# A change to a kernel

A Trainium2 kernel in Tile for eight cores. Each change is traced through the code before it is run; then its result is given, and at the end why.

## The inputs

From the reference program:

~~~python
D_MODEL = 1024
BATCH = 1
SEQ = 512
DEPTH = 2
GRID_W = 64
CTX_LEN = 256
EPS = 1e-6
DA_HEADS = 4
DA_HEAD_DIM = 64
DA_V_DIM = 2 * DA_HEAD_DIM
DA_WIDTH = DA_HEADS * 2 * DA_HEAD_DIM
ROPE_AXIS_DIM = DA_HEAD_DIM // 2
ROPE_THETA = 10000.0
Q_BLOCK = 128
CM_CHUNK = 128
CM_GROUPS = 4
CM_WIDTH = 512
CM_GROUP_W = CM_WIDTH // CM_GROUPS
FN_GROUPS = 4
FN_WIDTH = 512
FN_GROUP_W = FN_WIDTH // FN_GROUPS
N_BRANCH = 3
BRANCH_W = 512
SPLIT_POINTS = [DA_WIDTH, 2 * DA_WIDTH, 3 * DA_WIDTH, 3 * DA_WIDTH + CM_WIDTH,
                3 * DA_WIDTH + 2 * CM_WIDTH, 3 * DA_WIDTH + 2 * CM_WIDTH + FN_WIDTH]
IN_COLS = SPLIT_POINTS[-1] + N_BRANCH * D_MODEL
PEER_HEADS = 8
PEER_KEYS = 128
PEER_EXPERTS = PEER_KEYS * PEER_KEYS
PEER_QDIM = 256
PEER_HALF = PEER_QDIM // 2
PEER_TOPK = 16
PEER_TOKEN_BLOCK = 128
kernel_name = 'hybrid_diffattn_chunkmlp_fourier_peer_dit'
F32 = jnp.float32
_drawn_inputs = setup_float32
def setup_float32(seed: int = 0) -> dict:
    key = jax.random.key(0)
    ks = jax.random.split(key, 23)
    def nrm(k, shape, scale):
        return jax.random.normal(k, shape, F32) * scale
    D = D_MODEL
    return {
        'x': nrm(ks[0], (BATCH, SEQ, D), 1.0),
        'c': nrm(ks[1], (BATCH, D), 1.0),
        'ctx': nrm(ks[2], (BATCH, CTX_LEN, D), 1.0),
        'c_ctx': nrm(ks[3], (D,), 1.0),
        'w_ada': nrm(ks[4], (DEPTH, D, 6 * D), 0.5 * D ** -0.5),
        'b_ada': nrm(ks[5], (DEPTH, 6 * D), 0.02),
        'norm1_g': 1.0 + nrm(ks[6], (DEPTH, D), 0.02),
        'norm2_g': 1.0 + nrm(ks[7], (DEPTH, D), 0.02),
        'w_in': nrm(ks[8], (DEPTH, D, IN_COLS), D ** -0.5),
        'b_gate': nrm(ks[9], (DEPTH, N_BRANCH * D), 0.02),
        'q_norm_g': 1.0 + nrm(ks[10], (DEPTH, DA_HEAD_DIM), 0.02),
        'k_norm_g': 1.0 + nrm(ks[11], (DEPTH, DA_HEAD_DIM), 0.02),
        'lam_params': nrm(ks[12], (DEPTH, 4, DA_HEAD_DIM), 0.1),
        'subln_g': 1.0 + nrm(ks[13], (DEPTH, DA_V_DIM), 0.02),
        'cm_ln_g': 1.0 + nrm(ks[14], (DEPTH, CM_WIDTH), 0.02),
        'cm_w_s': nrm(ks[15], (DEPTH, CM_GROUPS, CM_CHUNK, CM_CHUNK), CM_CHUNK ** -0.5),
        'cm_b_s': 1.0 + nrm(ks[16], (DEPTH, CM_GROUPS, CM_CHUNK), 0.02),
        'w_branch': nrm(ks[17], (DEPTH, N_BRANCH, BRANCH_W, D), BRANCH_W ** -0.5),
        'w_out': nrm(ks[18], (DEPTH, D, D), D ** -0.5),
        'peer_w_q': nrm(ks[19], (DEPTH, D, PEER_HEADS * PEER_QDIM), D ** -0.5),
        'peer_sub_keys': nrm(ks[20], (DEPTH, PEER_HEADS, 2, PEER_KEYS, PEER_HALF), PEER_HALF ** -0.5),
        'peer_u': nrm(ks[21], (DEPTH, PEER_EXPERTS, D), D ** -0.5),
        'peer_v': nrm(ks[22], (DEPTH, PEER_EXPERTS, D), PEER_HEADS ** -0.5),
    }
def setup_float32(seed=0):
    import zlib
    import numpy as np
    out = dict(_drawn_inputs(seed))
    spreads = {}
    factors = {'norm1_g': 5.229,
     'norm2_g': 29.254,
     'b_gate': 8.0,
     'q_norm_g': 8.0,
     'k_norm_g': 8.0,
     'lam_params': 7.072,
     'subln_g': 64.0,
     'cm_ln_g': 8.0,
     'cm_b_s': 8.0}
    for name, (base, spread) in spreads.items():
        noise = np.random.default_rng([zlib.crc32(name.encode()), seed]).standard_normal(out[name].shape)
        drawn = base * np.exp(spread * noise) if base else spread * noise
        out[name] = jnp.asarray(drawn.astype(out[name].dtype))
    for name, factor in factors.items():
        out[name] = (out[name] * factor).astype(out[name].dtype)
    return out
def setup_inputs():
    return {k: jnp.asarray(v).astype(jnp.bfloat16) for k, v in setup_float32(0).items()}
~~~

## The kernel

This version passes the check below. Parts that the changes do not touch are left out, as marked.

~~~python
import math
import numpy as np
import concourse.bass as bass
import concourse.tile as tile
from concourse import mybir
from concourse.kernels.custom_comms.mesh import (
    tile_mesh_allgather_device,
    tile_mesh_alltoall_device,
)
F32 = mybir.dt.float32
F16 = mybir.dt.float16
BF = mybir.dt.bfloat16
U16 = mybir.dt.uint16
I32 = mybir.dt.int32
AF = mybir.ActivationFunctionType
OP = mybir.AluOpType
AX = mybir.AxisListType
ET = mybir.EngineType
ALL = {ET.SP, ET.PE, ET.Activation, ET.DVE, ET.Pool}
GROUPS = [list(range(8))]
EPS = 1e-6
PSUM = bass.MemoryType.PSUM
MESH = ("core_a", "core_b", "hbm")
def input_shard_spec():
    return {
        "w_ada": (None, None, MESH),
        "b_ada": (None, MESH),
        "cm_w_s": (None, ("core_a", "core_b"), None, None),
        "cm_b_s": (None, ("core_a", "core_b"), None),
        "peer_w_q": (None, None, MESH),
        "peer_sub_keys": (None, MESH, None, None, None),
        "peer_u": (None, MESH, None),
        "peer_v": (None, MESH, None),
    }
def _tables():
    t = {}
    t["ident"] = np.eye(128)
    t["iota"] = np.tile(np.arange(128.0), (128, 1))
# ... lines 39 to 44 left out
    def lay(x):
        x = x.reshape(4, 128, 1, 64).transpose(1, 0, 2, 3)
        return np.repeat(x, 2, 2).reshape(128, 512)
    t["cos"], t["sin"] = lay(cos), lay(sin)
    def dft(n):
        a = 2 * np.pi * ((np.arange(n)[:, None] * np.arange(n)[None, :]) % n) / n
        return np.cos(a) / math.sqrt(n), np.sin(a) / math.sqrt(n)
# ... lines 52 to 59 left out
def kernel(tc, ins, outs):
    _body(tc, ins, outs[0])
def _body(tc, ins, out, dbg=None):
    nc = tc.nc
    V, A, P, T, S = nc.vector, nc.scalar, nc.gpsimd, nc.tensor, nc.sync
    tabs = {k: nc.inline_tensor(v, name="tab_" + k) for k, v in _tables().items()}
    I = {k: v[tuple(slice(None) for _ in v.shape)] for k, v in ins.items()}
    TB = {k: v[tuple(slice(None) for _ in v.shape)] for k, v in tabs.items()}
    O = out[tuple(slice(None) for _ in out.shape)]
    pid = S.partition_id()
    def dump(name, ap):
        if dbg is not None and name in dbg:
            d = dbg[name]
            S.dma_start(d[tuple(slice(None) for _ in d.shape)], ap)
    def ag(o, i, pat):
        tile_mesh_allgather_device(tc, o, i, pat, replica_groups=GROUPS)
    def a2a(o, i, pat, **sizes):
        tile_mesh_alltoall_device(tc, o, i, pat, sizes=sizes or None, replica_groups=GROUPS)
    import contextlib
    with contextlib.ExitStack() as st:
        cp = st.enter_context(tc.tile_pool(name="const", bufs=1))
        wp = st.enter_context(tc.tile_pool(name="wts", bufs=1))
        pp = st.enter_context(tc.tile_pool(name="ps", bufs=8, space=PSUM))
        dp = st.enter_context(tc.tile_pool(name="dr", bufs=1, space=bass.MemoryType.DRAM))
        def ps(dt=F32):
            return pp.tile([128, 512 if dt == F32 else 1024], dt, name="ps", tag="ps", bufs=5)
        def psg(dt=F32):
            return pp.tile([128, 512 if dt == F32 else 1024], dt, name="pg", tag="pg", bufs=3)
        def const(name, shape, dt=F32, src=None, eng=None):
            t_ = cp.tile(shape, dt, name=name)
            if src is not None:
                (eng or S).dma_start(t_[:], src)
            return t_
        def rstd_of(ss, dim, npart, w, pool, nm):
            t_ = pool.tile([128, w], F32, name=nm + "_m", tag=nm + "_m")
            r_ = pool.tile([128, w], F32, name=nm + "_r", tag=nm + "_r")
            h_ = pool.tile([128, w], F32, name=nm + "_h", tag=nm + "_h")
            q_ = pool.tile([128, w], F32, name=nm + "_q", tag=nm + "_q")
# ... lines 98 to 107 left out
        def rstd_pool(ss, dim, r0, r1, w, pool, nm):
            t_ = pool.tile([128, w], F32, name=nm + "_m", tag=nm + "_m")
            r_ = pool.tile([128, w], F32, name=nm + "_r", tag=nm + "_r")
            V.tensor_scalar(t_[r0:r1], ss, 1.0 / dim, EPS, OP.mult, OP.add)
            P.tensor_tensor(r_[r0:r1], t_[r0:r1], mhalf[r0:r1, :w], OP.pow)
            return r_
        def norm_rows(pool, r0, r1, nm):
            xs = pool.tile([96, 1024], F32, name="xs", tag=nm + "xs")
            s2 = pool.tile([96, 2], F32, name="s2", tag=nm + "s2")
            for d2 in range(2):
                sl = slice(d2 * 512, d2 * 512 + 512)
                A.activation(xs[r0:r1, sl], xo[r0:r1, sl], AF.Square, accum_out=s2[r0:r1, d2:d2 + 1])
            V.tensor_add(s2[r0:r1, 0:1], s2[r0:r1, 0:1], s2[r0:r1, 1:2])
            r_ = rstd_pool(s2[r0:r1, 0:1], 1024, r0, r1, 1, pool, nm)
            A.activation(xs[r0:r1, 0:512], xo[r0:r1, 0:512], AF.Copy, scale=r_[r0:r1])
            V.tensor_scalar(xs[r0:r1, 512:1024], xo[r0:r1, 512:1024], r_[r0:r1], None, OP.mult)
            return xs
        def rows_T(xs, r0, r1):
            nr = r1 - r0
            pvs = []
            for g0 in (0, 4):
                pt = ps()
                pv = pt[:].rearrange("p (g c) -> p g c", g=4)[:, :, :nr]
                for g in range(4):
                    T.transpose(pv[:, g], xs[r0:r1, (g0 + g) * 128:(g0 + g) * 128 + 128], ident[r0:r1, r0:r1])
                pvs.append(pv)
            return pvs
        def modulate_rows(pool, l, r0, r1, pvs, aff, j, nm):
            nr = r1 - r0
            h32 = pool.tile([128, 8, nr], F32, name="h32", tag=nm + "h32")
# ... lines 138 to 147 left out
        def modulate_ctx(l, h32, pvs, aff, j):
            for g0, pv in zip((0, 4), pvs):
                for g in range(4):
                    A.activation(h32[:, g0 + g, 64:96], pv[:, g, 64:96], AF.Identity, scale=aff[l][:, g0 + g, 1:2], bias=modv[:, l, j][:, g0 + g, 1:2])
        def send_pair(pool, hv, dst, nm):
            hl = pool.tile([128, 2, 8, 32], F16, name="hl", tag=nm + "hl", bufs=2)
            A.copy(hl[:, 0], hv)
            V.tensor_sub(hl[:, 1], hv, hl[:, 0])
            ag(dst.rearrange("p r z k c -> p r (z k c)"), hl[:].rearrange("p z k c -> p (z k c)"), "R p f -> S p R f")
        def send_rows(pool, l, r0, r1, xs, aff, j, dst, nm, mid=None):
            pvs = rows_T(xs, r0, r1)
            if mid is not None:
                mid()
            h32 = modulate_rows(pool, l, r0, r1, pvs, aff, j, nm)
            for i, p in enumerate(range(r0 // 32, r1 // 32)):
                if p == 2 and r0 < 64:
                    modulate_ctx(l, h32, pvs, aff, j)
                send_pair(pool, h32[:, :, i * 32:i * 32 + 32], dst[p], nm)
        halls = {}
        def pieces(key, npair):
            if key not in halls:
                hx = wp.tile([128, 3, 4096], F16, name="hx", tag="hx")
                halls[key] = [hx[:, p].rearrange("p (r z k c) -> p r z k c", r=8, z=2, k=8) for p in range(npair)]
            return halls[key]
        def wi_parts(l, wi, parts):
            W = I["w_in"][l].rearrange("(k p) c -> p k c", p=128)
            for o_, src_, n_ in ((0, pid * 64, 64), (64, pid * 64 + 512, 64), (128, (pid // 2) * 128 + 1024, 128),
                                 (256, pid * 64 + 1536, 64), (320, pid * 64 + 2048, 64), (384, pid * 64 + 2560, 64),
                                 (448, pid * 128 + 3072, 128), (576, pid * 128 + 4096, 128), (704, pid * 128 + 5120, 128))[parts]:
                S.dma_start(wi[:, :, o_:o_ + n_], W[:, :, bass.ds(src_, n_)])
        def new_wi():
            return wp.tile([128, 8, 832], BF, name="wi", tag="w2")
# ... lines 180 to 183 left out
        gate = dp.tile([1, 16], F16, name="gate")
        gate2 = dp.tile([1, 16], F32, name="gate2")
        scr = [dp.tile([96, 128], F32, name=f"scr{l}") for l in range(2)]
        ap = st.enter_context(tc.tile_pool(name="ada", bufs=1))
        xr_ = wp.tile([96, 1024], F32, name="mrow", tag="mrow", bufs=1)
        xr = xr_[:].bitcast(BF)[:, 0:1024]
        cr = ap.tile([128, 2, 8], BF, name="cr")
        wab = wp.tile([128, 2, 8, 768], BF, name="wab", tag="big")
        wan = I["w_ada"].rearrange("l (k p) c -> l p k c", p=128)
        ba = ap.tile([128, 2, 6], BF, name="ba")
# ... lines 194 to 204 left out
        ident = const("ident", [128, 128], F32, TB["ident"])
# ... lines 206 to 209 left out
        iota32 = ap.tile([128, 128], F16, name="iota32")
# ... lines 211 to 214 left out
        ca = ap.tile([128, 2, 8], F32, name="ca")
        A.activation(ca[:], cr[:], AF.Silu)
        chl = ap.tile([128, 8, 2, 2], F16, name="chl")
        V.tensor_copy(chl[:, :, 0, :], ca[:].rearrange("p v k -> p k v"))
        V.tensor_sub(chl[:, :, 1, :], ca[:].rearrange("p v k -> p k v"), chl[:, :, 0, :])
        def mod_mm(l):
            pm = ps()
            pmv = pm[:, :24].rearrange("p (t z v) -> p t z v", t=6, z=2)
            for t in range(6):
                for k in range(8):
                    T.matmul(pmv[:, t], wab[:, l, k, t * 128:t * 128 + 128], chl[:, k], start=k == 0, stop=k == 7)
            mt = ap.tile([128, 6, 2], F32, name="mt", tag="mt", bufs=2)
            A.copy(mt[:], pmv[:, :, 0, :])
            md = ap.tile([128, 6, 2], F32, name="md", tag="md", bufs=2)
            V.tensor_add(md[:], mt[:], pmv[:, :, 1, :])
            V.tensor_tensor(md[:], md[:], ba[:, l].unsqueeze(2).to_broadcast([128, 6, 2]), OP.add)
            ag(modT[:, l].rearrange("p (r f) -> p r f", r=8), md[:].rearrange("p t v -> p (t v)"), "R p f -> S p R f")
        def mod_scr(l):
            pt = ps()
            T.transpose(pt[:96, :128], modT[:, l, :], ident[:])
            ms = ap.tile([96, 128], F32, name="ms", tag="ms", bufs=1)
            A.copy(ms[:], pt[:96, :128])
            S.dma_start(scr[l][:], ms[:])
        A1, A2 = {}, {}
        def mod_aff(l, js=(1, 4)):
            for j in js:
                d_, g_ = (A1, g1b) if j == 1 else (A2, g2b)
                d_[l] = const(f"A{j}_{l}", [128, 8, 2])
                V.tensor_scalar(d_[l][:], modv[:, l, j], 1.0, None, OP.add)
                V.tensor_tensor(d_[l][:], d_[l][:], g_[:, l].unsqueeze(2).to_broadcast([128, 8, 2]), OP.mult)
        mhalf = const("mhalf", [128, 16], F32)
        V.memset(mhalf[:], -0.5)
        identh = const("identh", [128, 128], F16)
# ... lines 248 to 253 left out
        def late_consts():
            V.tensor_copy(identh[:], ident[:])
            V.tensor_copy(identb[:], ident[:])
            V.memset(ones[:], 1.0)
            V.memset(ecst[:], math.e)
            V.tensor_copy(iotar[:], iota32[:].unsqueeze(2).to_broadcast([128, 128, 16]))
            V.memset(selm[:], 0.0)
            V.tensor_reduce(self_[:], ident[:].rearrange("p (r a) -> p a r", a=16), AX.X, OP.add)
            V.tensor_copy(selm[:, 80:96], self_[:])
        modv = modT[:].rearrange("p l (j k v) -> p l j k v", j=6, v=2)
        def mod_rows(l, j):
            t_ = wp.tile([96, 1024], F32, name="mrow", tag="mrow", bufs=1)
            src = scr[l][:].rearrange("(j k v) p -> j v k p", j=6, v=2)
            for v, lo, hi in ((0, 0, 64), (1, 64, 96)):
                s_ = src[j, v].unsqueeze(0)
                S.dma_start(t_[lo:hi, :].rearrange("q (k p) -> q k p", k=8), s_.to_broadcast([hi - lo, 8, 128]))
            return t_
        def transpose_rows(src, nrow, nk, dst_cb):
            for g0 in range(0, nk, 4):
                pt = ps()
                v = pt[:].rearrange("p (g c) -> p g c", g=4)
                gn = min(4, nk - g0)
                for g in range(gn):
                    T.transpose(v[:, g, :nrow], src(g0 + g), ident[:nrow, :nrow])
                dst_cb(g0, gn, v[:, :gn, :nrow])
        ov = O.rearrange("b (n r a) d -> (b n) a r d", r=8, a=16)
        for l in range(2):
# ... lines 281 to 286 left out
            with tc.tile_pool(name="ph1", bufs=1) as p1:
                qk = p1.tile([128, 6, 2, 64], F32, name="qk")
                vhl = p1.tile([128, 6, 2, 128], F16, name="vhl")
                zuv = p1.tile([128, 6, 128], F32, name="zuv")
                zfz = p1.tile([128, 6, 2, 2, 128], F16, name="zfz")
                bgb = p1.tile([128, 3], BF, name="bgb")
                bg = p1.tile([128, 3], F32, name="bg")
                wsb = p1.tile([128, 128], BF, name="wsb")
                wsT = p1.tile([128, 128], BF, name="wsT")
                bsb = p1.tile([128, 1], BF, name="bsb")
                bs = p1.tile([128, 1], F32, name="bs")
                lng_b = p1.tile([128, 64], BF, name="lng_b")
                qkgb = p1.tile([128, 128], BF, name="qkgb")
                qkg = p1.tile([128, 2, 64], F32, name="qkg")
                lpb = p1.tile([128, 256], BF, name="lpb")
                sgb = p1.tile([128, 128], BF, name="sgb")
                subg = p1.tile([128, 128], F32, name="subg")
                nlam = p1.tile([128, 1], F32, name="nlam")
                sq = p1.tile([128, 6, 2, 64], F32, name="sq")
                hl16 = p1.tile([128, 6, 5, 64], F16, name="hl16")
                qst = p1.tile([128, 768], F16, name="qst")
                kst = p1.tile([128, 768], F16, name="kst")
                klo = p1.tile([64, 768], F16, name="klo")
                nonlocal_wb, nonlocal_D, Dcs = [], [], []
                wbs = I["w_branch"][l].rearrange("b (k p) d -> p (b k) d", p=128)
                def smalls():
                    def bl(t_, src):
                        S.dma_start(t_, src.unsqueeze(0).to_broadcast([128, src.shape[0]]))
                    bl(qkgb[:, 0:64], I["q_norm_g"][l])
                    bl(qkgb[:, 64:128], I["k_norm_g"][l])
                    S.dma_start(lng_b[:], I["cm_ln_g"][l:l + 1, bass.ds(pid * 64, 64)].to_broadcast([128, 64]))
                    S.dma_start(bgb[:], I["b_gate"][l].rearrange("(n c d) -> c d n", n=3, d=128)[bass.ds(pid, 1)].rearrange("c d n -> (c d) n"))
                    S.dma_start(bsb[:], I["cm_b_s"][l].rearrange("g p -> p g"))
                    S.dma_start(wsb[:], I["cm_w_s"][l].rearrange("g p q -> p (g q)"))
                    bl(lpb[:], I["lam_params"][l].rearrange("a d -> (a d)"))
                    bl(sgb[:], I["subln_g"][l])
                def load_D():
                    for n in range(2):
                        D = p1.tile([128, 2, 2, 512], F16, name="D", tag="D", bufs=2)
                        nonlocal_D.append(D)
                        S.dma_start(D[:], TB["dftx"][n].rearrange("p (c z l) -> p c z l", c=2, z=2))
                def load_D2():
                    wb = wp.tile([128, 16, 1024], BF, name="wb", tag="big")
                    nonlocal_wb.append(wb)
                    for n in range(2):
                        D = wb[:, 12 + 2 * n:14 + 2 * n].rearrange("p a c -> p (a c)").bitcast(F16).rearrange("p (c z l) -> p c z l", c=2, z=2)
                        nonlocal_D.append(D)
                        S.dma_start(D, TB["dftx"][2 + n].rearrange("p (c z l) -> p c z l", c=2, z=2))
                def load_Dc():
                    Dc = p1.tile([128, 2, 2, 512], F16, name="D", tag="D", bufs=2)
                    Dcs.append(Dc[:].rearrange("p a b l -> p (a b l)").rearrange("p (n c z l) -> p n c z l", n=2, c=2, z=2))
                    S.dma_start(Dcs[0].rearrange("p n c z l -> p n (c z l)"), TB["dftc"].rearrange("n p f -> p n f"))
                def load_wb():
                    for k in range(12):
                        S.dma_start(nonlocal_wb[0][:, k], wbs[:, k])
                def small_compute():
# ... lines 343 to 350 left out
                    lpp = p1.tile([128, 2, 64], F32, name="lpp")
                    V.tensor_mul(lpp[:], lpv[:, :, 0], lpv[:, :, 1])
                    lps = p1.tile([128, 2], F32, name="lps")
                    V.tensor_reduce(lps[:], lpp[:], AX.X, OP.add)
                    lpe = p1.tile([128, 2], F32, name="lpe")
# ... lines 356 to 359 left out
                ys = p1.tile([128, 8, no], F32, name="ys")
                def fft(nm, n0, nn):
                    L_ = nn * 128
                    py = psg()
                    for n in range(nn):
                        D = nonlocal_D[n] if nm == "dftx" else Dcs[0][:, n]
# ... lines 366 to 374 left out
                def prep_a(n0, n1):
                    m = n1 - n0
                    V.tensor_mul(sq[:, n0:n1], qk[:, n0:n1], qk[:, n0:n1])
                    qs = p1.tile([128, 2 * m], F32, name="qs", tag="qs", bufs=2)
                    V.tensor_reduce(qs[:], sq[:, n0:n1].rearrange("p n a d -> p (n a) d"), AX.X, OP.add)
                    rqs[n0] = rstd_pool(qs[:], 64, 0, 128, 2 * m, p1, f"qk{n0}")
# ... lines 381 to 399 left out
                with tc.tile_pool(name="ph1h", bufs=1) as ph, tc.tile_pool(name="ph1x", bufs=1) as p2:
                    hp = ph.tile([128, 6, 2, 8, 8, 16], F16, name="hp")
# ... lines 402 to 420 left out
                    def relay(n):
                        m = n % 2
                        V.tensor_copy(hp[:, n].rearrange("p z k r a -> p r (z k) a"), hall[n // 2][:, :, :, :, m * 16:m * 16 + 16].rearrange("p r z k a -> p r (z k) a"))
# ... lines 424 to 476 left out
                with tc.tile_pool(name="ph1b", bufs=1) as p2:
                    wb = nonlocal_wb[0]
                    def qkT(n0, n1):
                        m = n1 - n0
                        pt, pl = psg(F16), psg(F16)
                        for i in range(m):
                            T.transpose(pt[:, i * 128:i * 128 + 128], hl16[:, n0 + i, 0:2].rearrange("p z d -> p (z d)"), identh[:])
                            T.transpose(pt[:, (m + i) * 128:(m + i) * 128 + 128], hl16[:, n0 + i, 2:4].rearrange("p z d -> p (z d)"), identh[:])
                            T.transpose(pl[:64, i * 128:i * 128 + 128], hl16[:, n0 + i, 4], identh[:])
                        A.copy(qst[:, n0 * 128:n1 * 128], pt[:, :m * 128])
                        V.tensor_copy(kst[:, n0 * 128:n1 * 128], pt[:, m * 128:2 * m * 128])
                        A.copy(klo[:, n0 * 128:n1 * 128], pl[:64, :m * 128])
                    prep_a(4, 6)
                    zu, zv = zuv[:, :, 0:64], zuv[:, :, 64:128]
                    st_ = p2.tile([128, 2, 6], F32, name="st_")
                    V.memset(st_[:], 0.0)
                    sqz = p2.tile([128, 6, 64], F32, name="sqz")
# ... lines 494 to 496 left out
                    stg = p2.tile([128, 8, 12], F32, name="stg")
# ... lines 498 to 501 left out
                    yrv = p2.tile([128, 8, no], F32, name="yrv")
                    a2a(yrv[:], ys[:], "R p S f -> S p R f")
                    qkT(0, 4)
                    msnd = p2.tile([128, nt, 64], F32, name="msnd")
                    mrcv = p2.tile([128, 8, 64], F32, name="mrcv")
                    def chunk_mix():
                        sts = p2.tile([128, 2, 6], F32, name="sts")
                        V.tensor_reduce(sts[:].rearrange("p a n -> p (a n)"), stg[:].rearrange("p r f -> p f r"), AX.X, OP.add)
                        mu = p2.tile([128, 6], F32, name="mu")
                        V.tensor_scalar(mu[:], sts[:, 0], 1.0 / 512, None, OP.mult)
                        mu2 = p2.tile([128, 6], F32, name="mu2")
                        V.tensor_mul(mu2[:], mu[:], mu[:])
                        var = p2.tile([128, 6], F32, name="var")
# ... lines 515 to 521 left out
                        vnh = p2.tile([128, 2, nt, 64], F16, name="vnh")
# ... lines 523 to 525 left out
                    def chunk_mm(vnh):
                        pc = psg()
                        for z in range(2):
                            T.matmul(pc[:, :nt * 64], wsT[:], vnh[:, z].rearrange("p n c -> p (n c)"), start=z == 0, stop=z == 1)
                        V.scalar_tensor_tensor(msnd[:], pc[:, :nt * 64].rearrange("p (n c) -> p n c", c=64), bs[:, 0:1], zu[:, :nt], OP.add, OP.mult)
                        a2a(mrcv[:no], msnd[:], "R (S a) n f -> S (n a) R f", a=16, n=nt)
                    osnd = p2.tile([128, nt, 128], F32, name="osnd")
                    orcv = p2.tile([128, 8, 128], F32, name="orcv")
                    gsnd = [p2.tile([128, 8, no], F32, name=f"gsnd{b}") for b in range(3)]
                    grcv = [p2.tile([128, 8, no], F32, name=f"grcv{b}") for b in range(3)]
                    nj = nt // 2
                    def gate_unit(b, j):
                        pgt = psg()
                        src, dst = hall[j], gsnd[b][:, :, 32 * j:32 * j + 32]
                        for k in range(8):
                            for z in range(2):
                                T.matmul(pgt[:, :256], wi[:, k, 448 + b * 128:576 + b * 128], src[:, :, z, k], start=k == 0 and z == 0, stop=k == 7 and z == 1)
                        A.activation(dst, pgt[:, :256].rearrange("p (r c) -> p r c", r=8), AF.Identity, bias=bg[:, b:b + 1])
                        if j == nj - 1:
                            a2a(grcv[b][:], gsnd[b][:], "R p S f -> S p R f")
                    Pts, PTs, rzs = {}, {}, {}
                    def chunks_of(n):
                        return ((0, 512), (512, 256)) if n < 4 else ((512, 256),)
                    def att_s(n):
                        chs = chunks_of(n)
                        mx = p2.tile([128, 2], F32, name="mx", tag="mx", bufs=2)
                        pS = []
                        for ci, (k0, kn) in enumerate(chs):
                            p_ = ps()
                            T.matmul(p_[:, :kn], qst[:, n * 128:n * 128 + 128], kst[:, k0:k0 + kn], start=True, stop=False)
                            T.matmul(p_[:, :kn], qst[0:64, n * 128:n * 128 + 128], klo[:, k0:k0 + kn], start=False, stop=True)
                            V.tensor_reduce(mx[:, ci:ci + 1], p_[:, :kn], AX.X, OP.max)
                            pS.append(p_)
                        nm_ = p2.tile([128, 1], F32, name="nm_", tag="nm_", bufs=2)
# ... lines 560 to 563 left out
                        Pt = Pts[n] = p2.tile([128, 768], F16, name="Pt", tag="Pt", bufs=2)
                        zz = p2.tile([128, 2], F32, name="zz", tag="zz", bufs=2)
                        for ci, (k0, kn) in enumerate(chs):
                            A.activation(Pt[:, k0:k0 + kn], pS[ci][:, :kn], AF.Exp, bias=nm_[:], accum_out=zz[:, ci:ci + 1])
                        rzs[n] = (p2.tile([128, 1], F32, name="rz", tag="rz", bufs=3), zz, len(chs))
                    def att_t(n):
                        rz, zz, nch = rzs[n]
                        kts = range(6) if n < 4 else (4, 5)
                        pT = psg(F16)
                        for i_, kt in enumerate(kts):
                            T.transpose(pT[:, i_ * 128:i_ * 128 + 128], Pts[n][:, kt * 128:kt * 128 + 128], identh[:])
                        PTs[n] = p2.tile([128, 768], F16, name="PT", tag="PT", bufs=2)
                        V.tensor_copy(PTs[n][:, :len(kts) * 128], pT[:, :len(kts) * 128])
# ... lines 577 to 581 left out
                    def att_o(n):
                        kts = list(range(6)) if n < 4 else [4, 5]
                        po = psg()
                        for i_, kt in enumerate(kts):
                            for z in range(2):
                                T.matmul(po[:, :128], PTs[n][:, i_ * 128:i_ * 128 + 128], vhl[:, kt, z], start=i_ == 0 and z == 0, stop=i_ == len(kts) - 1 and z == 1)
                        A.activation(osnd[:, n], po[:, :128], AF.Copy, scale=rzs[n][0][:])
                    units = [(b, j) for b in (2, 1, 0) for j in range(nj)]
                    brT = p2.tile([128, 12, 2, 96], F16, name="brT")
                    def mk(off):
                        def cb(g0, gn, pv):
                            A.copy(brT[:, off + g0:off + g0 + gn, 0, :no], pv)
                            V.tensor_sub(brT[:, off + g0:off + g0 + gn, 1, :no], pv, brT[:, off + g0:off + g0 + gn, 0, :no])
                        return cb
# ... lines 596 to 609 left out
                    while len(units) > nj:
                        gate_unit(*units.pop(0))
                    pf = psg()
                    pfv = pf[:].rearrange("p (g c) -> p g c", g=4)
                    for g in range(4):
# ... lines 615 to 621 left out
                    wo = wp.tile([128, 8, 1024], BF, name="wo", tag="w2")
# ... lines 623 to 630 left out
                    gy = p2.tile([128, 8, no], F32, name="gy")
                    gyT = p2.tile([128, 8, 2, no], F16, name="gyT")
                    pys = {}
                    def y_mm(b):
                        for half in range(2):
                            py = ps()
                            for dc in range(4):
                                d_ = (half * 4 + dc) * 128
                                for k in range(4):
                                    for z in range(2):
                                        T.matmul(py[:, dc * no:dc * no + no], wb[:, b * 4 + k, d_:d_ + 128], brT[:, b * 4 + k, z, :no], start=k == 0 and z == 0, stop=k == 3 and z == 1)
                            pys[b, half] = py
                    def y_ev(b, half):
                        pv3 = pys[b, half][:, :4 * no].rearrange("p (g c) -> p g c", g=4)
                        sl = slice(half * 4, half * 4 + 4)
                        if b == 2:
                            V.tensor_mul(gy[:, sl], pv3, grcv[b][:, sl])
                        else:
                            gt = p2.tile([128, 4, no], F32, name="gt", tag="gt", bufs=2)
                            V.tensor_mul(gt[:], pv3, grcv[b][:, sl])
                            V.tensor_add(gy[:, sl], gy[:, sl], gt[:])
# ... lines 652 to 656 left out
                    at = p2.tile([128, 4, 128], F32, name="at")
                    V.scalar_tensor_tensor(at[:no], ao[:, :, 1], nlam[:no], ao[:, :, 0], OP.mult, OP.add)
                    asq = sq[:, 0:4].rearrange("p n a d -> p n (a d)")
                    V.tensor_mul(asq[:no], at[:no], at[:no])
                    as_ = p2.tile([128, 4], F32, name="as_")
                    V.tensor_reduce(as_[:no], asq[:no], AX.X, OP.add)
                    ra = rstd_pool(as_[:no], 128, 0, no, 4, p2, "sub")
                    for h in range(4):
# ... lines 665 to 669 left out
                    for half in range(2):
                        sl = slice(half * 4, half * 4 + 4)
                        y_ev(0, half)
                        A.copy(gyT[:, sl, 0], gy[:, sl])
                        V.tensor_sub(gyT[:, sl, 1], gy[:, sl], gyT[:, sl, 0])
                    for q4 in range(4):
                        sl = slice(q4 * 256, q4 * 256 + 256)
                        px = ps()
                        for k in range(8):
                            for z in range(2):
                                T.matmul(px[:no, :256], gyT[:, k, z], wo[:, k, sl], start=k == 0 and z == 0, stop=k == 7 and z == 1)
                        gx = p2.tile([128, 256], F32, name="gx", tag="gx", bufs=2)
                        V.tensor_mul(gx[:no], px[:no, :256], m2[:no, sl])
# ... lines 683 to 685 left out
            wq = wp.tile([128, 8, 256], BF, name="wq", tag="wq")
# ... lines 687 to 689 left out
            skb = wp.tile([128, 2, 128], BF, name="skb", tag="skb")
            S.dma_start(skb[:], I["peer_sub_keys"][l].rearrange("h c k d -> k (h c) d"))
            vw = wp.tile([128, 16, 1024], BF, name="vw", tag="big")
            def load_vw(i):
                S.dma_start(vw[:, i], I["peer_v"][l, i * 128:i * 128 + 128, :])
# ... lines 695 to 697 left out
            def load_un(i):
                uns[i] = p1.tile([128, 1024], BF, name="un", tag="un", bufs=3)
                S.dma_start(uns[i][:], I["peer_u"][l, i * 128:i * 128 + 128, :])
            with tc.tile_pool(name="ph2", bufs=1) as p1:
                act = p1.tile([128, 16, nt // 2, 8, 32], F16, name="act")
                h2x = pieces((l, 2), nt // 2)
                Ga = [p1.tile([128, 8, 256], F16, name=f"Ga{n}") for n in range(nt)]
                sc = p1.tile([128, nt, 256], F32, name="sc")
                skT = p1.tile([128, 2, 128], F32, name="skT")
                rr = p1.tile([128, nt * 2], F32, name="rr")
                v16s, i16s = {}, {}
                def weave(*gens):
                    gens = list(gens)
                    while gens:
                        for g_ in list(gens):
                            if next(g_, gens) is gens:
                                gens.remove(g_)
                def ta(n):
                    v16 = v16s[n] = p1.tile([128, 2, 16], F32, name="v16", tag="v16", bufs=3)
                    i16 = i16s[n] = p1.tile([128, 2, 16], U16, name="i16", tag="i16", bufs=3)
                    s_ = [sc[:, n, c * 128:c * 128 + 128] for c in range(2)]
                    t_ = [p1.tile([128, 128], F32, name="sc2", tag="sc2", bufs=2) for c in range(2)]
                    for c in range(2):
                        V.max(v16[:, c, 0:8], s_[c])
                        yield
                    for c in range(2):
                        V.match_replace(t_[c][:], v16[:, c, 0:8], s_[c], -3.0e38)
                        yield
                    for c in range(2):
                        V.max_index(i16[:, c, 0:8], v16[:, c, 0:8], s_[c])
                        yield
                    for c in range(2):
                        V.max(v16[:, c, 8:16], t_[c][:])
                        yield
                    for c in range(2):
                        V.max_index(i16[:, c, 8:16], v16[:, c, 8:16], t_[c][:])
                        yield
                uts = {}
                def tp(i):
                    pu = ps(BF)
                    for k in range(8):
                        T.transpose(pu[:, k * 128:k * 128 + 128], uns[i][:, k * 128:k * 128 + 128], identb[:])
                    if 3 <= i < 13:
                        load_un(i + 3)
                    uts[i] = p1.tile([128, 8, 128], BF, name="ut", tag="ut", bufs=4)
                    A.copy(uts[i][:].rearrange("p k e -> p (k e)"), pu[:])
                with tc.tile_pool(name="ph2a", bufs=1) as p2:
                    qT2 = p2.tile([128, 2, nt, 128], F32, name="qT2")
# ... lines 746 to 748 left out
                    send_rows(p2, l, 0, no, xs, A2, 3, h2x, "n2")
                    tp(0)
                    tp(1)
                    tp(2)
                    S.dma_start(gate[:], h2x[nt // 2 - 1][0:1, 0, 0, 0, 0:16])
                    for i in range(3, 6):
                        load_un(i)
                    m5 = mod_rows(l, 5)
                    pk = ps(BF)
                    for c in range(2):
                        T.transpose(pk[:, c * 128:c * 128 + 128], skb[:, c], identb[:])
                    A.copy(skT[:].rearrange("p c k -> p (c k)"), pk[:, :256])
                    pms = psg()
                    ng = nt // 2
                    pqs = {}
                    def wq_mm(g):
                        pqs[g] = [ps(), ps()]
                        for c in range(2):
                            for z in range(2):
                                for k in range(8):
                                    T.matmul(pqs[g][c][:, :256], wq[:, k, c * 128:c * 128 + 128], h2x[g][:, :, z, k], start=k == 0 and z == 0, stop=k == 7 and z == 1)
                    qqs = {}
                    def wq_ev(g):
                        for c in range(2):
                            A.copy(qT2[:, c, 2 * g:2 * g + 2].rearrange("p n (r a) -> p n r a", a=16), pqs[g][c][:, :256].rearrange("p (r n a) -> p n r a", n=2, a=16))
                        qqs[g] = p2.tile([128, 2, 2, 128], F32, name="qq", tag="qq", bufs=2)
                        V.tensor_mul(qqs[g][:], qT2[:, :, 2 * g:2 * g + 2], qT2[:, :, 2 * g:2 * g + 2])
                    def scores(g):
                        for n in (2 * g, 2 * g + 1):
                            pS2 = psg()
                            for c in range(2):
                                T.matmul(pS2[:, c * 128:c * 128 + 128], qT2[:, c, n], skT[:, c], start=True, stop=True)
                            A.copy(sc[:, n], pS2[:, :256])
                        for n in (2 * g, 2 * g + 1):
                            for c in range(2):
                                T.matmul(pms[:, n * 2 + c:n * 2 + c + 1], qqs[g][:, c, n - 2 * g], ones[:], start=True, stop=True)
                        g4 = slice(4 * g, 4 * g + 4)
                        V.tensor_scalar(rr[:, g4], pms[:, g4], 1.0 / 128, EPS, OP.mult, OP.add)
                        P.tensor_tensor(rr[:, g4], rr[:, g4], mhalf[:, 0:4], OP.pow)
                    for g in range(ng):
                        wq_mm(g)
                        wq_ev(g)
                        if g > 0:
                            scores(g - 1)
                            if g == 1:
                                weave(ta(0))
                    tp(3)
                    scores(ng - 1)
                with tc.tile_pool(name="ph2b", bufs=1) as p2:
                    rls, sels = {}, {}
                    def tb(n):
                        v16, i16 = v16s[n], i16s[n]
                        cand = p2.tile([128, 256], F32, name="cand", tag="cand", bufs=1)
                        ts = p2.tile([128, 16], F32, name="ts", tag="ts", bufs=2)
                        pos = p2.tile([128, 16], U16, name="pos", tag="pos", bufs=2)
                        t_ = p2.tile([128, 256], F32, name="cnd2", tag="cnd2", bufs=1)
                        dts = p2.tile([128, 16], F32, name="dts", tag="dts", bufs=2)
                        ex = p2.tile([128, 16], F32, name="ex", tag="ex", bufs=2)
                        sels[n] = (ex, pos)
                        V.tensor_tensor(v16[:], v16[:], rr[:, 2 * n:2 * n + 2].unsqueeze(2).to_broadcast([128, 2, 16]), OP.mult)
                        yield
                        V.tensor_tensor(cand[:].rearrange("p (a b) -> p a b", a=16), v16[:, 0].unsqueeze(2).to_broadcast([128, 16, 16]), v16[:, 1].unsqueeze(1).to_broadcast([128, 16, 16]), OP.add)
                        yield
                        V.max(ts[:, 0:8], cand[:])
                        yield
                        V.match_replace(t_[:], ts[:, 0:8], cand[:], -3.0e38)
                        yield
                        V.max_index(pos[:, 0:8], ts[:, 0:8], cand[:])
                        yield
                        V.max(ts[:, 8:16], t_[:])
                        yield
                        V.tensor_scalar(dts[:], ts[:], ts[:, 0:1], None, OP.subtract)
                        P.tensor_tensor(ex[:], ecst[:], dts[:], OP.pow)
                        yield
                        V.max_index(pos[:, 8:16], ts[:, 8:16], t_[:])
                        yield
                    def tc_(n):
                        ex, pos = sels.pop(n)
                        i16 = i16s[n]
                        sel = p2.tile([128, 3, 16], F32, name="sel", tag="sel", bufs=2)
                        i16f = p2.tile([128, 2, 16], F16, name="i16f", tag="i16f", bufs=2)
                        pr = p2.tile([128, 2, 16], U16, name="pr", tag="pr", bufs=2)
                        prf = p2.tile([128, 2, 16], F16, name="prf", tag="prf", bufs=2)
                        eq = p2.tile([128, 2, 16, 16], F16, name="eq", tag="eq", bufs=1)
                        gz = p2.tile([128, 1], F32, name="gz", tag="gz", bufs=2)
                        V.tensor_single_scalar(pr[:, 0], pos[:], 4, OP.logical_shift_right)
                        V.tensor_single_scalar(pr[:, 1], pos[:], 15, OP.bitwise_and)
                        V.tensor_copy(i16f[:], i16[:])
                        yield
                        V.tensor_copy(prf[:], pr[:])
                        yield
                        for c in range(2):
                            V.tensor_tensor(eq[:, c], prf[:, c].unsqueeze(1).to_broadcast([128, 16, 16]), iotar[:, 0:16], OP.is_equal)
                        yield
                        V.tensor_tensor(eq[:], eq[:], i16f[:].unsqueeze(3).to_broadcast([128, 2, 16, 16]), OP.mult)
                        yield
                        V.tensor_reduce(gz[:], ex[:], AX.X, OP.add)
                        yield
                        V.tensor_reduce(sel[:, 0:2], eq[:].rearrange("p c r s -> p c s r"), AX.X, OP.add)
                        V.reciprocal(gz[:], gz[:])
                        yield
                        V.tensor_scalar(sel[:, 2], ex[:], gz[:], None, OP.mult)
                        rl = p2.tile([16, 8, 48], F32, name="rl", tag="rl", bufs=1)
                        a2a(rl[:], sel[:].rearrange("p c k -> p (c k)"), "R (S a) f -> S a R f", a=16)
                        rls[n] = rl
                        yield
                    Lsts, obs, Gss = {}, {}, {}
                    rlcs = {}
                    def rlcopy(n):
                        rlcs[n] = p2.tile([16, 3, 128], F32, name="rlc", tag="rlc", bufs=1)
                        A.copy(rlcs[n][:].rearrange("p c (r k) -> p c r k", r=8), rls[n][:].rearrange("p r (c k) -> p c r k", c=3))
                    def rlt(n):
                        rlc = rlcs[n]
                        pl = psg()
                        for c in range(3):
                            T.transpose(pl[:, c * 16:c * 16 + 16], rlc[:, c], ident[:16, :16])
                        Lsts[n] = p2.tile([128, 3, 16], F16, name="Lst", tag="Lst", bufs=2)
                        A.copy(Lsts[n][:].rearrange("p c t -> p (c t)"), pl[:, :48])
                    def hot(n):
                        oa = p2.tile([128, 128, 16], F16, name="oa", tag="oa", bufs=2)
                        ob = p2.tile([128, 128, 16], F16, name="ob", tag="ob", bufs=2)
                        def bc(c):
                            return Lsts[n][:, c].unsqueeze(1).to_broadcast([128, 128, 16])
                        obs[n] = (oa, ob)
                        V.tensor_tensor(oa[:], iotar[:], bc(0), OP.is_equal)
                        yield
                        V.tensor_tensor(ob[:], iotar[:], bc(1), OP.is_equal)
                        yield
                        V.tensor_tensor(oa[:], oa[:], bc(2), OP.mult)
                        yield
                    def gmat(n):
                        oa, ob = obs[n]
                        Gs = p2.tile([128, 128, 16], F16, name="Gs", tag="Gs", bufs=2)
                        for t0 in range(0, 16, 4):
                            pg = ps() if t0 == 12 else psg()
                            pgv = pg[:].rearrange("p (i t) -> p i t", t=4)
                            for t in range(4):
                                T.matmul(pgv[:, :, t], ob[:, :, t0 + t], oa[:, :, t0 + t], start=True, stop=True)
                            A.copy(Gs[:, :, t0:t0 + 4], pgv)
                        Gss[n] = Gs
                    def g_send(n):
                        a2a(Ga[n][:], Gss.pop(n)[:].rearrange("p (s i) t -> p s (i t)", s=8), "R p S f -> S p R f")
                    def cyc_a(n):
                        weave(*([tb(n + 1)] if n + 1 < nt else []), *([hot(n - 1)] if n > 0 else []))
                    def cyc_b(n):
                        if n > 0:
                            gmat(n - 1)
                            g_send(n - 1)
                        weave(*([tc_(n + 1)] if n + 1 < nt else []), *([ta(n + 2)] if n + 2 < nt else []))
# ... lines 898 to 906 left out
                    def fire(now):
                        while pend and pend[0][0] <= now:
                            _, kind, n = pend.pop(0)
                            (cyc_a, cyc_b, rlcopy, rlt)[kind](n)
                    prs, ans = {}, {}
                    def an_of(n, a=0, b=16):
                        if a == 0:
                            ans[n] = p2.tile([128, 16, 8, 16], F16, name="an", tag="oa", bufs=2)
                        V.tensor_tensor(ans[n][:, a:b], act[:, a:b, n // 2, :, (n % 2) * 16:(n % 2) * 16 + 16], Ga[n][:].rearrange("p r (i t) -> p i r t", i=16)[:, a:b], OP.mult)
                    weave(tb(0), ta(1))
                    weave(tc_(0))
                    for i in range(16):
# ... lines 919 to 921 left out
                        if i > 0 and i + 3 < 16:
                            tp(i + 3)
                        for gs in ((0, 1), (2,))[:ng - 1]:
                            ph = ps()
                            for gi, g in enumerate(gs):
                                for k in range(8):
                                    T.matmul(ph[:, gi * 256:gi * 256 + 256], uts[i][:, k], h2x[g][:, :, 0, k], start=k == 0, stop=k == 7)
                            w_ = len(gs) * 256
                            if i == 14 and gs[0] == 0:
                                an_of(0, 0, 13)
                            A.activation(act[:, i, gs[0]:gs[0] + len(gs)].rearrange("p g r c -> p (g r c)"), ph[:, :w_], AF.Gelu)
# ... lines 933 to 936 left out
                    def vred(n, pool, gtt):
# ... lines 938 to 941 left out
                        for d2 in range(2):
                            for z in range(2):
                                T.matmul(pxs[g][d2][:m], selm[:, 80 - 16 * n:80 - 16 * n + m], prs[n][:, z, d2 * 512:d2 * 512 + 512], start=n % 2 == 0 and z == 0, stop=n % 2 == 1 and z == 1)
                        if n % 2 == 1:
                            for q4 in range(4):
                                sl = slice(q4 * 256, q4 * 256 + 256)
                                gt = pool.tile([96, 256], F32, name="gt", tag=gtt, bufs=1)
# ... lines 949 to 951 left out
                    def out_pair(p):
                        r0, r1 = 32 * p, 32 * p + 32
                        xb = p2.tile([64, 1024], BF, name="xb", tag="xb", bufs=1)
                        V.tensor_copy(xb[r0:r1], xo[r0:r1])
                        if not xas:
                            xas[0] = p2.tile([64, 8, 1024], BF, name="xa", tag="xa")
                        xa = xas[0]
                        ag(xa[r0:r1], xb[r0:r1], "R p f -> S p R f")
                        for n in (2 * p, 2 * p + 1):
                            S.dma_start(ov[n], xa[n * 16:n * 16 + 16])
                    def after_pair(p):
                        if last:
                            out_pair(p)
                        else:
                            nxt[p] = norm_rows(p2, 32 * p, 32 * p + 32, "n1")
# ... lines 967 to 969 left out
                    for n in range(nt):
                        pse = p2.tile([128, 2, 1024], F16, name="pse", tag="Gs", bufs=2)
                        for d2 in range(2):
                            sl = slice(d2 * 512, d2 * 512 + 512)
                            pv_ = ps()
                            for i in range(16):
                                if i % 4 == 0:
                                    fire(te * 16 + tv * n + (d2 * 16 + i) * tv / 32)
                                T.matmul(pv_[:], ans[n][:, i].rearrange("p r a -> p (r a)"), vw[:, i, sl], start=i == 0, stop=i == 15)
                            A.copy(pse[:, 0, sl], pv_[:])
                            if d2 == 0 and n + 1 < nt:
                                an_of(n + 1)
                            V.tensor_sub(pse[:, 1, sl], pv_[:], pse[:, 0, sl])
                        if not last and n == nt - 1:
                            prs[n] = wp.tile([128, 2, 1024], F16, name="prl", tag="wq")
                        else:
                            prs[n] = p2.tile([128, 2, 1024], F16, name="prc", tag="ob", bufs=2)
# ... lines 987 to 997 left out
                        def vred_tail(pool, vred=vred):
                            vred(5, pool, "gt")
# ... lines 1000 to 1003 left out
~~~

## The check

Each version is built for the chip and then run in the instruction-level simulator with its race detector on. The run must end, and the outputs must be finite and agree with the reference within bounds. A version can fail by a data race, a semaphore race, a deadlock, NaN or inf, wrong values, a read of memory that it has not written, or a refusal by the build. The simulator fills memory that was never written with NaN and refuses most reads of bytes that still belong to an earlier tile. Tile gives a tile its slot at its first write; tiles of one tag take their slots in the order in which the code first writes them, while other ready work may be reordered; a deadlock over slots is found when the kernel is built.

## Change 1, to the kernel above

~~~diff
--- before.py
+++ after.py
@@ -739,8 +739,10 @@
                         T.transpose(pu[:, k * 128:k * 128 + 128], uns[i][:, k * 128:k * 128 + 128], identb[:])
                     if 3 <= i < 13:
                         load_un(i + 3)
-                    uts[i] = p1.tile([128, 8, 128], BF, name="ut", tag="ut", bufs=4)
-                    A.copy(uts[i][:].rearrange("p k e -> p (k e)"), pu[:])
+                    if i % 2 == 0:
+                        uts["p"] = p1.tile([128, 2, 8, 128], BF, name="ut", tag="ut", bufs=2)
+                    uts[i] = uts["p"][:, i % 2]
+                    A.copy(uts[i].rearrange("p k e -> p (k e)"), pu[:])
                 with tc.tile_pool(name="ph2a", bufs=1) as p2:
                     qT2 = p2.tile([128, 2, nt, 128], F32, name="qT2")
                     for i in range(3):
@@ -825,7 +827,7 @@
                     def tc_(n):
                         ex, pos = sels.pop(n)
                         i16 = i16s[n]
-                        sel = p2.tile([128, 3, 16], F32, name="sel", tag="sel", bufs=2)
+                        sel = p2.tile([128, 3, 16], F16, name="sel", tag="sel", bufs=2)
                         i16f = p2.tile([128, 2, 16], F16, name="i16f", tag="i16f", bufs=2)
                         pr = p2.tile([128, 2, 16], U16, name="pr", tag="pr", bufs=2)
                         prf = p2.tile([128, 2, 16], F16, name="prf", tag="prf", bufs=2)
@@ -844,24 +846,25 @@
                         yield
                         V.tensor_reduce(gz[:], ex[:], AX.X, OP.add)
                         yield
-                        V.tensor_reduce(sel[:, 0:2], eq[:].rearrange("p c r s -> p c s r"), AX.X, OP.add)
+                        with nc.allow_low_precision(reason="one nonzero integer below 128 in each sum"):
+                            V.tensor_reduce(sel[:, 0:2], eq[:].rearrange("p c r s -> p c s r"), AX.X, OP.add)
                         V.reciprocal(gz[:], gz[:])
                         yield
                         V.tensor_scalar(sel[:, 2], ex[:], gz[:], None, OP.mult)
-                        rl = p2.tile([16, 8, 48], F32, name="rl", tag="rl", bufs=1)
+                        rl = p2.tile([16, 8, 48], F16, name="rl", tag="rl", bufs=2)
                         a2a(rl[:], sel[:].rearrange("p c k -> p (c k)"), "R (S a) f -> S a R f", a=16)
                         rls[n] = rl
                         yield
                     Lsts, obs, Gss = {}, {}, {}
                     rlcs = {}
                     def rlcopy(n):
-                        rlcs[n] = p2.tile([16, 3, 128], F32, name="rlc", tag="rlc", bufs=1)
+                        rlcs[n] = p2.tile([16, 3, 128], F16, name="rlc", tag="rlc", bufs=1)
                         A.copy(rlcs[n][:].rearrange("p c (r k) -> p c r k", r=8), rls[n][:].rearrange("p r (c k) -> p c r k", c=3))
                     def rlt(n):
                         rlc = rlcs[n]
-                        pl = psg()
+                        pl = psg(F16)
                         for c in range(3):
-                            T.transpose(pl[:, c * 16:c * 16 + 16], rlc[:, c], ident[:16, :16])
+                            T.transpose(pl[:, c * 16:c * 16 + 16], rlc[:, c], identh[:16, :16])
                         Lsts[n] = p2.tile([128, 3, 16], F16, name="Lst", tag="Lst", bufs=2)
                         A.copy(Lsts[n][:].rearrange("p c t -> p (c t)"), pl[:, :48])
                     def hot(n):
@@ -911,7 +914,7 @@
                     prs, ans = {}, {}
                     def an_of(n, a=0, b=16):
                         if a == 0:
-                            ans[n] = p2.tile([128, 16, 8, 16], F16, name="an", tag="oa", bufs=2)
+                            ans[n] = p1.tile([128, 16, 8, 16], F16, name="an", tag="ut", bufs=2)
                         V.tensor_tensor(ans[n][:, a:b], act[:, a:b, n // 2, :, (n % 2) * 16:(n % 2) * 16 + 16], Ga[n][:].rearrange("p r (i t) -> p i r t", i=16)[:, a:b], OP.mult)
                     weave(tb(0), ta(1))
                     weave(tc_(0))
@@ -919,8 +922,8 @@
                         fire(te * i)
                         if i % 2 == 0:
                             load_vw(8 + i // 2)
-                        if i > 0 and i + 3 < 16:
-                            tp(i + 3)
+                        if i >= 2 and i + 2 < 16:
+                            tp(i + 2)
                         for gs in ((0, 1), (2,))[:ng - 1]:
                             ph = ps()
                             for gi, g in enumerate(gs):
~~~

### Trace

1. The hunks in order.
 - `tp`: the `ut` tile becomes `[128, 2, 8, 128]` BF with bufs=2, made at even i under `uts["p"]`; `uts[i]` is now a view of half of it.
 - `tc_`: `sel` goes from F32 to F16.
 - `tc_`: the reduce into `sel[:, 0:2]` is wrapped in `allow_low_precision`; `rl` becomes F16 with bufs=2.
 - `rlcopy` and `rlt`: `rlc` becomes F16, the PSUM tile becomes `psg(F16)`, the identity becomes `identh`.
 - `an_of`: the `an` tile moves from p2 tag `oa` to p1 tag `ut`, bufs=2.
 - The main loop: `tp(i + 3)` for i>0 becomes `tp(i + 2)` for i>=2.

2. Which `tp` calls run? Before: tp(0), tp(1), tp(2), tp(3), then i=1..12 gives tp(4)..tp(15). After: tp(0..3), then i=2..13 gives tp(4)..tp(15). Each index is called once and in order, so no `uts[i]` is missing. At i the matmul reads `uts[i]`; tp(i) was issued at iteration i-2, or in ph2a for i<4.

3. Do the two `ut` slots suffice? The pairs are (0,1), (2,3), (4,5), and so on. Pair (4,5) is first written by tp(4), issued at i=2 before the matmuls of i=2. It needs the slot of pair (0,1), whose last readers are the matmuls of i=0 and i=1, issued earlier. At i=3, tp(5) writes the other half of pair 4. At i=4, tp(6) opens pair (6,7) and needs pair (2,3) released; its readers at i=2 and i=3 came earlier. The last opening, tp(14) at i=12, needs pair (10,11), read by i=10 and i=11. Every slot wait points backward in code order.

4. Does the PE queue cycle with the copy? tp(4)'s transposes write a `ps` PSUM tile, and the A.copy waits for the matmuls of i=1, which precede them on PE. The matmul of i=4 then waits for that copy. No edge points forward.

5. `load_un(i + 3)` sits inside tp for 3<=i<13. tp(3) loads 6, and tp(12) loads 15. `un` has bufs=3: tp(3) runs in ph2a after loads 3 to 5, and load 6 takes the slot of `uns[3]`, just read by tp(3)'s transposes. The change alters only when later calls occur: tp(i) reads `uns[i]`, loaded by tp(i-3). Loads 0 to 2 are in left-out lines, unaltered. This closes.

6. Now `an` in tag `ut`: `[128, 16, 8, 16]` F16 is 2048 elements, 4096 bytes. The paired `ut` is 2*8*128 = 2048 BF, also 4096 bytes. Tag total: two slots of 4096 = 8192 bytes, against four of 2048 = 8192 before. No growth.

7. When is `an` 0 first written? `an_of(0, 0, 13)` runs at i=14, after the matmuls for i=14 with gs=(0,1) are issued and before the Gelu of i=14. The live `ut` tiles are pair (12,13) and pair (14,15). `an` 0 takes the slot of (12,13), whose last readers are the matmuls of i=13, already issued. That is backward. `act[:, 0:13]` was written by Gelu at i<=12. The tail of `an` 0, columns 13 to 15, is written within lines 967 to 969, left out; they call an existing function whose signature is unchanged.

8. `an` 1: `an_of(n + 1)` for n=0 is called in the last loop at d2=0, after the matmuls of the i loop. It takes the slot of pair (14,15), last read by the matmuls of i=15. `an` 2 takes the slot of `an` 0, and its call at n=1, d2=0 comes after `an` 0's last readers, both d2 passes of n=0. Under `oa` there were two slots too, shared with `hot(n)`.

9. What about `oa` after `an` leaves? `hot(n)` still allocates `oa` with bufs=2, from p2. Its tile is 128*16*2 = 4096 bytes, so the slots stay. `oa` loses users, which only frees slots. But in the old order `an` 0 interleaved with `hot`; now `hot(n)` waits for `gmat(n-2)`, whose matmuls come earlier through cyc_b. This closes.

10. Is p1 in `an_of` the ph2 pool? Inside the loop, `p1` is rebound by `with tc.tile_pool(name="ph2", bufs=1) as p1`, and `ut` was made there too. ph2 outlives ph2b, so the tile lives long enough.

11. `sel` as F16: three writers. `tensor_reduce` sums eq times index: one nonzero value up to 127, exact. The reduce of F16 into an F16 output is the builder's low-precision case and is wrapped. Does `with` around the call inside a generator leak? It closes before the yield that follows reciprocal. `V.tensor_scalar(sel[:, 2], ex[:], gz[:], ...)` writes F16 softmax weights; `Lst` was F16 already, so the value was rounded once to F16 by the copy before. Now the rounding occurs earlier and passes unchanged. Same numbers.

12. `a2a(rl, sel)`: F16 in both, 48 elements a row, `S a R f` shapes unchanged: [16, 8, 48]. The chunk is now 96 bytes per partition per peer. Other collectives in this code send F16, such as `Ga`. The library's alltoall is called with matching dtypes. The Trainium skill states DMA casts need GpSimd; no cast arises here since both sides are F16.

13. `rl` bufs=2: 8*48*2 = 768 bytes a slot, 1536 total, against 1536 before for one F32 slot. No growth. `rls[n]` is read by rlcopy(n). With two slots, tile n+1 can be received while n is unread, which loosens the order. Does a remote write land before the peer's slot is free? The peer's write readiness is handled by the same ready signals inside the library, and both cores run the same rotation.

14. `rlcopy`: F16 to F16 on ScalarE, legal. `rlc` is 16 partitions, 3*128 F16. `rlt`: transpose of `rlc[:, c]`, a [16, 128] input, into `pl[:, c*16:c*16+16]`, F16 PSUM of [128, 1024], 2048 bytes, one bank. The Trainium skill's PSUM page says a 2-byte transpose writes its slots in pairs as one 4-byte word: 16 columns is even, unit step, offsets 0, 32, 64 bytes, all on 4-byte boundaries. So each lands properly. It also clears the bank's bits, which nothing accumulates on here.

15. `identh`: F16 identity, filled by `late_consts`, whose call is in left-out lines; `qkT` already reads it as `identh[:]` in ph1b of the same layer, before ph2. `identh[:16, :16]` starts at partition 0, like `rlc`. Dtypes match: F16 input, F16 identity, F16 output.

16. `A.copy(Lsts, pl[:, :48])` reads F16 PSUM, which is legal on ScalarE, and writes SBUF F16. `Lst` is [128, 3, 16]: values up to 127 are exact, so `is_equal` against `iotar` still holds.

17. PSUM order with tp shifted: tp uses `ps` (bufs=5), issued between `ph` tiles and `gmat`'s t0==12 tile. Each is evacuated by A.copy or Gelu issued soon after. At i=14, `an_of` on DVE sits between the matmul and Gelu, but Gelu does not wait on it; it waits on PE.

18. Could `an` 0 on DVE wait for something behind it? It needs `Ga[0]`, sent from g_send(0) in cyc_b(1), fired by `pend`. The firing table is left out and unaltered, and passed with the same call place.

19. Does anything else read `uts[i][:]` with the tile meaning? `uts[i][:, k]` in the matmul now indexes a view [128, 8, 128] and yields [128, 128]. `uts[i].rearrange` in tp acts on an AP. `uts["p"]` shares a dict with integer keys without collision.

20. Weighing: the riskiest access is `an` 0 entering the `ut` slot of pair (12,13) at i=14, closed by the matmuls of i=13 preceding it in the code and by `tp(14)` having opened the other slot at i=12. No fault was found in the F16 route: `identh`, the even transposes and the wrapped reduce all hold. The forecast is a pass, with remaining doubt on the left-out firing table.

Verdict before the run: it passes the check (chance of passing: 83 in 100).

### Result

The version passed the check.

## Why change 1 passed

A near version was refused by the build:

~~~text
ValueError: Not accumulating in float32! This might be a precision bug. Fix or silence `with nc.allow_low_precision(reason=...):`
~~~

From that version to this one:

~~~diff
--- before.py
+++ after.py
@@ -847,5 +847,6 @@
                         V.tensor_reduce(gz[:], ex[:], AX.X, OP.add)
                         yield
-                        V.tensor_reduce(sel[:, 0:2], eq[:].rearrange("p c r s -> p c s r"), AX.X, OP.add)
+                        with nc.allow_low_precision(reason="one nonzero integer below 128 in each sum"):
+                            V.tensor_reduce(sel[:, 0:2], eq[:].rearrange("p c r s -> p c s r"), AX.X, OP.add)
                         V.reciprocal(gz[:], gz[:])
                         yield
~~~

The place most easily broken is the reduce whose output became half precision. `sel` is now `p2.tile([128, 3, 16], F16, ...)`, and `V.tensor_reduce(sel[:, 0:2], ..., AX.X, OP.add)` adds into it. The near version has the same F16 `sel` with the reduce bare, and the build refused it: "Not accumulating in float32!". The line that keeps this version buildable is `with nc.allow_low_precision(reason="one nonzero integer below 128 in each sum"):`. The rule comes from the message; it silences a check and changes no arithmetic.

The stated reason also holds. `eq` is one-hot over 16 slots, multiplied by an index below 128, so each sum has at most one nonzero integer, exact in F16. The gate weight was already rounded to F16 in `Lst`, so rounding it in `sel` loses nothing more.

The slot change holds too. `an` moves to tag `ut`, and both tiles take 4096 bytes. `an` 0 follows pair (12,13), last read by the matmuls of i=13, before `an_of(0, 0, 13)` at i=14. `tp(i + 2)` from i=2 opens each pair only after the readers of the pair two before it, so no slot wait points forward.

On a chip. No chip run of this version is shown, and a pass in the simulator leaves that open.

The trace in hindsight. The forecast was right. Step 11 decided it: the wrapped reduce with exact sums, together with steps 3, 7 and 8 on the slots. Step 5's "loaded by tp(i-3)" holds only from tp(6) on; `uns[4]` and `uns[5]` are loaded by the loop `for i in range(3, 6)` in ph2a. Step 11 is false in "three writers": two instructions write `sel`, the reduce its first two planes and `V.tensor_scalar` the third. Step 13 is right in "1536 total, against 1536 before for one F32 slot": `rl` has 8*48 = 384 elements, so 768 bytes in F16, 1536 for two slots, and one F32 slot was 384*4 = 1536; but its "handled by the same ready signals inside the library" is a guess, since the library is not printed. Steps 7 and 18 rest on left-out lines (the tail of `an` 0, the table `pend`), and step 15 on the unseen call of `late_consts`. The pass settles those doubts for the simulator only.

To carry over. When a reduce's output tile is narrowed to F16, check that the builder's low-precision guard wraps that very call and that each sum is exact in F16. When a tile moves to another tag, check that the last readers of the slot it takes come earlier in the code.
